# A change to a kernel

A Trainium2 kernel in raw Bass. Each change is traced through the code before it is run; then its result is given, and at the end why.

## The inputs

From the reference program:

~~~python
D_MODEL = 1024
BATCH = 1
SEQ = 2048
DEPTH = 1
DEC_BATCH = 8
DEC_SEQ = 1
PAST_LEN = 16384
PAGE_SIZE = 128
D_MIX = D_MODEL
W_A = D_MIX // 2
W_B = D_MIX - W_A
CHUNK = 128
H_A = 4
P_A = W_A // H_A
GROUP_B = 16
G_B = W_B // GROUP_B
N_STATE = 64
D_IN = 2 * W_A + W_B
N_EXPERTS = 16
N_EXPERT_GROUPS = 4
EXPERTS_PER_GROUP = N_EXPERTS // N_EXPERT_GROUPS
TOP_K = 2
D_FF_EXPERT = D_MODEL // 4
DEEPNORM_ALPHA = (2 * DEPTH) ** 0.25
DEEPNORM_BETA = (8 * DEPTH) ** -0.25
LN_EPS = 1e-5
DT_MIN = 1e-3
DT_MAX = 1e-1
kernel_name = "hymba_gmlp_s5_sharedrouter_moe_step"
~~~

The reference program's inputs, by name, type and shape:

~~~text
x_prompt: float32 [1, 2048, 1024]
x_sample: float32 [8, 1, 1024]
state_ssm_re: float32 [1, 8, 32, 64]
state_ssm_im: float32 [1, 8, 32, 64]
w_in: float32 [1, 1024, 1536]
w_out: float32 [1, 1024, 1024]
ln_v_g: float32 [1, 512]
ln_v_b: float32 [1, 512]
w_s: float32 [1, 4, 128, 128]
b_s: float32 [1, 4, 128]
ssm_a_re: float32 [1, 32, 64]
ssm_a_im: float32 [1, 32, 64]
ssm_log_dt: float32 [1, 32]
ssm_b_re: float32 [1, 32, 64, 16]
ssm_b_im: float32 [1, 32, 64, 16]
ssm_c_re: float32 [1, 32, 16, 64]
ssm_c_im: float32 [1, 32, 16, 64]
ssm_d: float32 [1, 32, 16]
w_glu: float32 [1, 32, 16, 16]
b_glu: float32 [1, 32, 16]
ln1_g: float32 [1, 1024]
ln1_b: float32 [1, 1024]
ln2_g: float32 [1, 1024]
ln2_b: float32 [1, 1024]
w_router: float32 [1024, 16]
router_bias: float32 [16]
w_gate: float32 [1, 16, 1024, 256]
w_up: float32 [1, 16, 1024, 256]
w_down: float32 [1, 16, 256, 1024]
~~~

## The kernel

This version passes the check below. Parts that the changes do not touch are left out, as marked.

~~~python
from contextlib import ExitStack, contextmanager
import concourse.bass as bass
from concourse import mybir
P = 128
F32 = mybir.dt.float32
I32 = mybir.dt.int32
F32R = mybir.dt.float32r
HIGH = -4096
PARTS = ((0, 0), (0, 1), (1, 0))
U32 = mybir.dt.uint32
ACT = mybir.ActivationFunctionType
ALU = mybir.AluOpType
# ... lines 13 to 15 left out
SEQ = 2048
NS = 8
WA = 512
FT = WA // P
HA = 4
G, Q, N = 32, 16, 64
PAIRS = G // 2
L = 16
HALF = L // 2
K = SEQ // L
SUP = 512
NSUP = SEQ // SUP
KS = SUP // L
CH = SEQ // P
# ... lines 30 to 37 left out
class Place:
    END = 229344
    def __init__(self, nc, at):
        self.nc, self.at = nc, at
    def __call__(self, name, shape, dt=F32):
        size = 4
        for n in shape[1:]:
            size *= n
        assert self.at + size <= self.END, f"{name} ends at {self.at + size}"
        tensor = self.nc.alloc_sbuf_tensor_at(name, shape, dt, offset=self.at)
        self.at += -(-size // 32) * 32
        return tensor
class Chain:
    def __init__(self, engine, sem):
        self.engine, self.sem, self.n, self.base = engine, sem, 0, None
# ... lines 53 to 58 left out
    def mark(self, instruction):
        instruction.then_inc(self.sem, 1)
        self.n += 1
    def settle(self):
        self.engine.wait_ge(self.sem, self.value())
    def enter(self, i, per):
        self.before, self.per = self.n, per
        self.base, self.n = i * per + self.before, 0
    def leave(self, times):
        assert self.n == self.per, f"{self.n} steps an iteration, not {self.per}"
        self.base, self.n = None, self.before + times * self.per
def hybrid_step(nc, a, o):
    ctx = ExitStack()
    with ctx, nc.allow_non_contiguous_dma(reason="small parameters are laid out by state"):
        KB = 1024
        keep = Place(nc, 17408)
        def sb(name, shape, dt=F32, where=keep):
            return where(name, shape, dt)
        held = []
        def phase_sem(name):
            held.append(nc.alloc_semaphore(name))
            return held[-1]
        def sems(names):
            return [phase_sem(n) for n in names.split()]
        @contextmanager
        def phase():
            with ExitStack() as ph:
                yield ph
            nc.clear_and_free_semaphores(held)
            held.clear()
# ... lines 89 to 95 stand in the diff
        XH = 2 * P
        NH = SEQ // XH
        xt_dram = [dram(f"x_turned_{n}", [NH, P, KD * (XH + NS)]) for n in ("high", "low")]
        x1_dram = dram("x1_rows", [SEQ + NS, D])
        wd_dram = [dram(f"w_down_{n}", [E, P, 4 * SUP]) for n in ("high", "low")]
        wd_src = a["w_down"][0].rearrange("e (p k) (h f) -> e p (k h) f", p=P, h=2)
        NUNITS = 4 * E
        acc_dram = dram("acc_rows", [SEQ + NS + 2 * P, D])
        ident = sb("ident", [P, P])
# ... lines 105 to 111 left out
        r16 = sb("r16", [P, PAIRS])
# ... lines 113 to 122 left out
        us = sb("us", [NS, 2, WA])
        us_t = sb("us_t", [P, 2, FT, NS], where=Place(nc, us_at))
        base = keep.at
# ... lines 126 to 140 left out
        ust = sb("ust", [P, 4, L, KS], where=pb)
        v_re, v_im = sb("v_re", [P, 4, L, Q], where=pb), sb("v_im", [P, 4, L, Q], where=pb)
        q_mat = sb("q_mat", [P, 2, 2, L, Q], where=pb)
        s_mat = sb("s_mat", [P, 2, 4 * P], where=pb)
# ... lines 145 to 158 left out
        with phase() as ph:
# ... lines 160 to 162 left out
            pst = ph.enter_context(nc.psum_tensor("pst", [P, 4 * P], F32))
# ... lines 164 to 176 left out
            ust_stored = [phase_sem(f"ust_stored{i}") for i in range(4)]
# ... lines 178 to 180 left out
            SLOTS = {"x2": 30, "x3": 30, "y4": 16, "y5": 20, "y6": 24, "y7": 28}
# ... lines 182 to 187 left out
            AUNITS = len(UNITS)
            wd_ld, wd_st = ({s: phase_sem(f"wd_{k}_{s}") for s in SLOTS} for k in ("in", "stored"))
            wd_high, wd_low = sems("a_wd_high a_wd_low")
# ... lines 191 to 203 left out
            s_stored = [phase_sem(f"s_stored{i}") for i in range(2)]
# ... lines 205 to 208 left out
            def _(sp):
# ... lines 210 to 241 left out
                def units(n):
# ... lines 243 to 247 left out
                    for j, s, m in units_at(n):
# ... lines 249 to 252 left out
                        sp.dma_start(wd_part(s, 0, False), wd_src[j // 4, :, j % 4]).then_inc(wd_ld[s], 16)
                rows_in(4)
                rows_in(5)
                for i in range(NH):
# ... lines 257 to 262 left out
                    for f in range(FT):
                        n = i * FT + f
# ... lines 265 to 275 stand in the diff
                sp.wait_ge(xs_smp, FT)
                sp.dma_start(us_dram.rearrange("(f p) n -> p f n", p=P), us_t[:, 1]).then_inc(k_stored, 16)
# ... lines 278 to 280 left out
                for h in range(2):
                    sp.dma_start(k_dram[h * P:(h + 1) * P, :], k_lag[:, h, :]).then_inc(k_stored, 16)
# ... lines 283 to 289 stand in the diff
                    sp.wait_ge(xt_stored[b], (NH // 2 - 1) * 32)
            @block.gpsimd
            def _(gp):
                gp.memset(ident[:], 0.0).then_inc(id_zero, 1)
                gp.wait_ge(id_zero, 1)
                gp.affine_select(out=ident[:], in_=ident[:], compare_op=ALU.not_equal, fill=1.0, base=0,
                                 pattern=[[-1, P]], channel_multiplier=1).then_inc(id_ready, 1)
                for f in range(FT):
                    part = slice(f * P, (f + 1) * P)
                    gp.wait_ge(w_hi_set, 2 * f + 2)
                    gp.tensor_tensor(w_lo[1][:, :, part], w_raw[1][:, :, part], w_hi[1][:, :, part].bitcast(F32),
                                     ALU.subtract).then_inc(w_lo_pool, 1)
                gp.dma_start(braw[:, 0], bass.AP(tensor=a["ssm_b_re"].tensor, offset=0,
                             ap=[[Q, P], [2 * N * Q, PAIRS], [1, Q]])).then_inc(b_in, 16)
                gp.dma_start(braw[:, 1], bass.AP(tensor=a["ssm_b_im"].tensor, offset=0,
                             ap=[[Q, P], [2 * N * Q, PAIRS], [1, Q]])).then_inc(b_in, 16)
# ... lines 306 to 412 left out
            def _(dve):
# ... lines 414 to 416 left out
                def low(c):
                    i = c // 2
                    for h in range(2):
                        part = (slice(None), slice(4 * h, 4 * h + 4), slice(c % 2 * P, (c % 2 + 1) * P))
                        dve.wait_ge(x_hi_set, 2 * c + h + 1)
                        v.tensor_tensor(xt[1][i % 2][part], tp[h][:, :].rearrange("p (k n) -> p k n", k=4),
                                        xt[0][i % 2][part].bitcast(F32), ALU.subtract).then_inc(x_lo_set, 1)
                def w_low(f):
                    part = slice(f * P, (f + 1) * P)
                    dve.wait_ge(w_hi_set, 2 * f + 1)
                    v.tensor_tensor(w_lo[0][:, :, part], w_raw[0][:, :, part], w_hi[0][:, :, part].bitcast(F32),
                                    ALU.subtract).then_inc(w_lo_dve, 1)
# ... lines 429 to 435 stand in the diff
                                  pxs[f % 2][:, 0:XH].rearrange("p (k j) -> p k j", j=L)).then_inc(xs_out, 1)
                    for j, s, m in units_at(i * FT + f, 2):
                        dve.wait_ge(wd_high, j + 1)
                        v.tensor_tensor(wd_part(s, 0, True), wd_part(s, 0, False), wd_part(s, 1, True).bitcast(F32),
                                        ALU.subtract).then_inc(wd_low, 1)
# ... lines 441 to 599 left out
            def _(pe):
# ... lines 601 to 613 left out
                def one(i, f, w):
# ... lines 615 to 620 left out
                    cols = XH + NS if i == NH - 1 else XH
# ... lines 622 to 635 left out
                def pair_mats(pair):
                    f = pair % 4
                    pe.wait_ge(v_ready, 2 * pair + 2)
                    if pair:
                        pe.wait_ge(st_out, pair)
                    for h in range(2):
                        for m, vm in enumerate((v_re, v_im)):
                            win = vm[:, f].rearrange("p d q -> p (d q)")[:, h * P:(h + 1) * P]
                            mm = t.transpose(pst[:, (2 * h + m) * P:(2 * h + m + 1) * P], win, ident[:])
                    mm.then_inc(st_prod, 1)
                    if pair == 0:
                        pe.wait_ge(cq_ready, 1)
                    else:
                        pe.wait_ge(kv_out, pair)
                    for h in range(2):
                        for m, (vm, cm) in enumerate(((v_re, cb_re), (v_im, cb_im))):
                            win = vm[:, f].rearrange("p d q -> p (d q)")[:, h * P:(h + 1) * P]
                            mm = t.matmul(pkv[:, h, :], win, cm[:, pair].rearrange("p h q -> p (h q)"),
# ... lines 654 to 700 left out
                for _ in range(26):
                    t.matmul(tp[0][:, 0:P], ident[:], ident[:], start=True, stop=True)
        pc = Place(nc, base + 16 * KB)
        cos_k, sin_k = sb("cos_k", [P, PAIRS, K], where=pc), sb("sin_k", [P, PAIRS, K], where=pc)
        us1 = sb("us1", [P, G, NS], where=Place(nc, Place.END - G * NS * 4))
        toep = sb("toep", [P, L, WA], where=pc)
# ... lines 707 to 726 stand in the diff
            bs_row = sb("bs_row", [P, HA, P], where=pt)
            gate_b = bs_row
            ones = sb("ones", [P, P], where=pt)
            g_col, b_col = sb("g_col", [P, HA], where=pt), sb("b_col", [P, HA], where=pt)
            vg = sb("vg", [P, 4, WA], where=pt)
            vn = sb("vn", [P, 4, WA], where=pt)
# ... lines 733 to 768 left out
            BUNITS = 3
            u_at = Place(nc, base + 117 * KB)
            wd_raw = [sb(f"wd_raw{s}", [P, SUP], where=Place(nc, u_at.at + s * 4 * KB)) for s in range(3)]
            wd_lo = [sb(f"wd_lo{s}", [P, SUP], F32R, where=Place(nc, u_at.at + s * 4 * KB)) for s in range(3)]
            wd_hi = [sb(f"wd_hi{s}", [P, SUP], F32R, where=Place(nc, u_at.at + s * 4 * KB + 2 * KB)) for s in range(3)]
            assert pl.at <= u_at.at
            wd_ld, wd_st = ([phase_sem(f"b_wd_{k}{s}") for s in range(3)] for k in ("in", "stored"))
            wd_high, wd_low = sems("b_wd_high b_wd_low")
            block = ph.enter_context(nc.Block())
            @block.sync
            def _(sp):
# ... lines 780 to 786 left out
                sp.dma_start(gs_row, bass.AP(tensor=a["ln_v_g"].tensor, offset=0, ap=[[0, NS], [1, WA]])).then_inc(smp_in, 16)
                sp.dma_start(bs8[:], bass.AP(tensor=a["ln_v_b"].tensor, offset=0, ap=[[0, NS], [1, WA]])).then_inc(smp_in, 16)
                sp.dma_start(g_col[:], bass.AP(tensor=a["ln_v_g"].tensor, offset=0, ap=[[1, P], [P, HA]])).then_inc(col_in, 16)
                sp.dma_start(b_col[:], bass.AP(tensor=a["ln_v_b"].tensor, offset=0, ap=[[1, P], [P, HA]])).then_inc(col_in, 16)
# ... lines 791 to 799 stand in the diff
                    for h, part in enumerate((wd_hi[j % 3], wd_lo[j % 3])):
                        sp.dma_start(wd_dram[h][u // 4, :, u % 4 * SUP:(u % 4 + 1) * SUP], part[:].bitcast(F32)).then_inc(wd_st[j % 3], 16)
                def unit_in(j):
                    u = AUNITS + j
                    sp.dma_start(wd_raw[j % 3][:], wd_src[u // 4, :, u % 4]).then_inc(wd_ld[j % 3], 16)
# ... lines 805 to 815 left out
                sp.dma_start(o["v_sample"][0, :, 0, :], vs[:]).then_inc(vs_stored, 16)
                sp.wait_ge(us_in, 16)
# ... lines 818 to 824 stand in the diff
            def _(gp):
                gp.memset(us1[:], 0.0).then_inc(us_zero, 1)
# ... lines 827 to 982 left out
            def _(pe):
# ... lines 984 to 991 left out
                for c in range(CH + LAG):
# ... lines 993 to 1002 left out
                    if c < CH:
# ... lines 1004 to 1007 left out
                        for k in range(KD):
                            for x, w in PARTS:
                                lhs = xv[x][c // 2 % 2][:, k, c % 2 * P:(c % 2 + 1) * P]
# ... lines 1011 to 1028 left out
        yb = sb("yb", [P, CH, FT, P], where=Place(nc, base + 64 * KB))
# ... lines 1030 to 1033 left out
        with phase() as ph:
            assert ps_.at <= base + 128 * KB
            ps_ = Place(nc, base)
            smat = sq[:, :, 0, :].rearrange("p s (h r c) -> p s h r c", h=2, r=2)
            qmat = sq[:, :, 1, :].rearrange("p s (r c) -> p s r c", r=2)
            SG = 4
            CUNITS, FIRST_C, CS = PAIRS // 2, AUNITS + BUNITS, 2
# ... lines 1041 to 1051 stand in the diff
            ts_at = ps_.at
            ts = sb("ts", [P, 4, PAIRS, NS], where=ps_)
            ys_row = sb("ys_row", [NS, WA], where=ps_)
            assert ps_.at <= base + 16 * KB
            fin = sb("fin", [P, 2, PAIRS], where=pt)
# ... lines 1057 to 1063 left out
            wd_raw, wd_lo, wd_hi = ([sb(f"c_wd_{n}{s}", [P, SUP], dt, where=Place(nc, at[s])) for s in range(CS)]
# ... lines 1065 to 1069 left out
            d8 = k_lag[0:NS, 1, :]
            yts = sb("yts", [P, 2, FT, NS], where=pt)
            pst = [ph.enter_context(nc.psum_tensor(f"p_state{i}", [P, 2, P + NS], F32)) for i in range(2)]
# ... lines 1073 to 1082 stand in the diff
            wd_ld, wd_st = ([phase_sem(f"c_wd_{k}{s}") for s in range(CS)] for k in ("in", "stored"))
            wd_high, wd_low, wg_ld, wg_high, wg_low = sems("c_wd_high c_wd_low g_wd_in g_wd_high g_wd_low")
            QUADS = PAIRS // 4
            psy = py[0][0][0:NS].rearrange("p g j q -> p (g j q)")
            block = ph.enter_context(nc.Block())
# ... lines 1088 to 1102 stand in the diff
                sp.wait_ge(y_prod, PAIRS)
                sp.dma_start(w_out[:], a["w_out"][0].rearrange("(k p) n -> p k n", p=P)).then_inc(w_out_in, 16)
                sp.wait_ge(fin_copied, 1)
# ... lines 1106 to 1116 left out
            def _(gp):
# ... lines 1118 to 1127 left out
                gp.affine_select(out=wbd, in_=wbd, compare_op=ALU.is_ge, fill=0.0, base=Q - 1,
                                 pattern=[[0, FT], [Q, 8], [0, Q]], channel_multiplier=-1).then_inc(wg_set, 1)
# ... lines 1130 to 1134 left out
                for n in range(CUNITS):
                    j, s = FIRST_C + n, n % CS
                    if n >= CS:
                        piece_out(n - CS)
                        gp.wait_ge(wd_st[s], n // CS * 32)
                    gp.dma_start(wd_raw[s][:], wd_src[j // 4, :, j % 4]).then_inc(wd_ld[s], 16)
                for n in range(CUNITS - CS, CUNITS):
                    piece_out(n)
                for s in range(CS):
# ... lines 1144 to 1164 stand in the diff
                    act.wait_ge(glu_prod, n + 1)
                    if n >= SG:
                        act.wait_ge(glu_set, n - SG + 1)
                    nc.scalar.activation(sg[:, n % SG, :], pgl[n % 2], ACT.Sigmoid, bias=bglu[:, n // 4:n // 4 + 1]).then_inc(glu_sig, 1)
                def round_pieces(ns):
                    act.wait_ge(wg_ld, GUNITS * 16)
                    for n in ns:
                        nc.scalar.copy(wg_hi[n][:], wg_raw[n][:]).then_inc(wg_high, 1)
# ... lines 1173 to 1176 left out
                nc.scalar.activation(mixs[:, 1, :], ys_row[:, 0:WA], ACT.Gelu_apprx_tanh).then_inc(ys_gelu, 1)
# ... lines 1178 to 1181 left out
                nc.scalar.copy(yts[:, 0], pst[1][:, 0, 0:FT * NS].rearrange("p (f s) -> p f s", s=NS)).then_inc(ys_copied, 1)
# ... lines 1183 to 1190 left out
                act.wait_ge(w_out_in, 16)
            @block.vector
            def _(dve):
                v = nc.vector
                ch = Chain(dve, cdch)
# ... lines 1196 to 1245 stand in the diff
                    dve.wait_ge(glu_sig, n + 1)
                    part = yb[:, n % 4 * 4:n % 4 * 4 + 4, n // 4, :]
# ... lines 1248 to 1254 stand in the diff
                    dve.wait_ge(h0_set, 1)
                    sh = [P, PAIRS, NS]
                    lr, li = (x[:, 1, :].unsqueeze(2).broadcast_to(sh) for x in (p_re, p_im))
                    for k, (x, y) in enumerate([(lr, h0[:, 0]), (li, h0[:, 1]), (lr, h0[:, 1]), (li, h0[:, 0])]):
                        ch.mark(v.tensor_tensor(ts[:, k], x, y, ALU.mult))
                    ch.settle()
                    ch.mark(v.tensor_tensor(ts[:, 0], ts[:, 0], ts[:, 1], ALU.subtract))
                    ch.mark(v.tensor_tensor(ts[:, 2], ts[:, 2], ts[:, 3], ALU.add))
                    ch.settle()
                    v.tensor_tensor(h0[:, 0], ts[:, 0], bus[:, 0], ALU.add).then_inc(hs_set, 1)
                    v.tensor_tensor(h0[:, 1], ts[:, 2], bus[:, 1], ALU.add).then_inc(hs_set, 1)
                def state_rows(n):
                    dve.wait_ge(st_turned, n + 1)
                    v.tensor_copy(h_rows[:, n // 4, (n % 4) * 512:(n % 4 + 1) * 512],
                                  ptr[n % 2][0:NS].rearrange("p a b -> p (a b)")).then_inc(st_copied, 1)
# ... lines 1270 to 1278 left out
                for n in range(8):
                    glu(7 + n)
                    state_rows(n)
                    if n in (3, 6):
                        for k in range(n // 6 * 2, n // 6 * 2 + 2):
                            dve.wait_ge(wg_high, k + 1)
                            v.tensor_tensor(wg_lo[k][:], wg_raw[k][:], wg_hi[k][:].bitcast(F32), ALU.subtract).then_inc(wg_low, 1)
                glu(15)
                dve.wait_ge(gs_sig, FT)
                v.tensor_tensor(mixs_t[:, FT:KD, :], yts[:, 0], yts[:, 1], ALU.mult).then_inc(mix_set, 1)
# ... lines 1289 to 1348 stand in the diff
                    f = n // 4
                    t.matmul(pgl[n % 2], wbd[:, f].rearrange("p g q -> p (g q)"), yb[:, n % 4 * 4:n % 4 * 4 + 4, f, :],
                             start=True, stop=True).then_inc(glu_prod, 1)
                def carried_in():
                    pe.wait_ge(h0_in, 32)
                    flat = ptr[1][:, :, :].rearrange("p a b -> p (a b)")
# ... lines 1355 to 1359 left out
                def sample_out():
                    pe.wait_ge(hs_set, 2)
                    for c in range(PAIRS):
                        dst = psy[:, c * 2 * Q:(c + 1) * 2 * Q]
                        t.matmul(dst, h0[:, 0, c, :], cb_re[:, c].rearrange("p h q -> p (h q)"), start=True, stop=False)
                        mm = t.matmul(dst, h0[:, 1, c, :], cb_im[:, c].rearrange("p h q -> p (h q)"), start=False, stop=True)
                    mm.then_inc(ys_prod, 1)
                def state_rows(n):
                    if n >= 2:
                        pe.wait_ge(st_copied, n - 1)
                    for c in range(4):
# ... lines 1371 to 1378 stand in the diff
                sample_out()
                glu(6)
                pe.wait_ge(fin_copied, 1)
                def sample_gate_in():
                    pe.wait_ge(ys_gelu, 1)
                    for f in range(FT):
                        mm = t.transpose(pst[1][:, 0, f * NS:(f + 1) * NS], mixs[:, 1, f * P:(f + 1) * P], ident[0:NS, 0:NS])
                    mm.then_inc(ys_turned, 1)
                def sample_gate():
                    pe.wait_ge(ys_copied, 1)
                    for f in range(FT):
                        mm = t.matmul(pst[1][:, 0, 64 + f * NS:64 + (f + 1) * NS], wbd[:, f].rearrange("p g q -> p (g q)"),
                                      yts[:, 0, f, :], start=True, stop=True)
                    mm.then_inc(gs_prod, 1)
                for n in range(8):
                    glu(7 + n)
                    state_rows(n)
                    if n == 2:
                        sample_gate_in()
# ... lines 1398 to 1404 stand in the diff
        BIG = 1e30
        ROWS = SEQ + NS
        NT = (2 * ROWS + E * (P - 1)) // P
        GS = 4
# ... lines 1409 to 1424 left out
        with phase() as ph:
# ... lines 1426 to 1459 left out
            ptr = [ph.enter_context(nc.psum_tensor(f"p_x1t{i}", [P, 4, P], F32)) for i in range(2)]
# ... lines 1461 to 1468 left out
            wd_ld, wd_st = ([phase_sem(f"d_wd_{k}{i}") for i in range(2)] for k in ("in", "stored"))
            wd_high, wd_low = sems("d_wd_high d_wd_low")
# ... lines 1471 to 1493 left out
            def _(sp):
# ... lines 1495 to 1503 left out
                def stores(p, b):
                    rows = bass.ds(p * P - P, P)
# ... lines 1506 to 1515 left out
                for n in range(2):
                    rows = slice(SEQ + NS + n * P, SEQ + NS + n * P + P)
# ... lines 1518 to 1610 left out
            def _(act):
# ... lines 1612 to 1628 left out
                def parts(p, n=P):
# ... lines 1630 to 1675 left out
            def _(dve):
# ... lines 1677 to 1723 left out
                def residual(c, b, half, n=P):
                    dve.wait_ge(z_in[b], (half + 1) * 16)
                    dve.wait_ge(o_prod, c + 1)
                    for m in range(2):
                        cols = slice(m * SUP, (m + 1) * SUP)
# ... lines 1729 to 1858 left out
        with phase() as ph:
# ... lines 1860 to 1881 left out
            gi, si = sb("gi", [P, GS], U32, where=late), sb("si", [P, 2], U32, where=late)
# ... lines 1883 to 1893 left out
            rows = Place(nc, base + 35 * KB)
            g2_row, b2_row = sb("g2_row", [P, D], where=rows), sb("b2_row", [P, D], where=rows)
            rows = Place(nc, base + 32 * KB)
# ... lines 1897 to 1901 left out
            rows = Place(nc, ya_at)
# ... lines 1903 to 1914 left out
            rows = Place(nc, zi_at)
# ... lines 1916 to 2094 left out
            def _(dve):
# ... lines 2096 to 2185 left out
                def step(i, b, begun=2, last=False):
                    if not last:
                        slot = dve.value_load(tab[0:1, 2, bass.ds(i, 1)], min_val=0, max_val=1)
# ... lines 2189 to 2214 left out
                fin = Chain(dve, fdch)
# ... lines 2216 to 2245 left out
            def _(act):
# ... lines 2247 to 2261 left out
                def regs(i):
                    slot = act.value_load(tab[0:1, 2, bass.ds(i, 1)], min_val=0, max_val=1)
# ... lines 2264 to 2275 left out
                def step(i, b, begun=2, last=False):
                    if not last:
                        slot, ready = regs(i)
# ... lines 2279 to 2362 left out
            def _(pe):
# ... lines 2364 to 2394 left out
                def gate_up(i, b, first, between):
                    slot = pe.value_load(tab[0:1, 0, bass.ds(i, 1)], min_val=0, max_val=1)
# ... lines 2397 to 2480 left out
~~~

## The check

Each version is built for the chip and then run in the instruction-level simulator with its race detector on. The run must end, and the outputs must be finite and agree with the reference within bounds. A version can fail by a data race, a semaphore race, a deadlock, NaN or inf, wrong values, a read of memory that it has not written, or a refusal by the build. The simulator fills memory that was never written with NaN and refuses most reads of bytes that still belong to an earlier tile.

## Change 1, to the kernel above

~~~diff
--- before.py
+++ after.py
@@ -89,7 +89,7 @@
             nc.all_engine_barrier()
         def dram(name, shape, dt=F32):
             return nc.dram_tensor(name, shape, dt).ap()
-        u_dram = dram("u_blocks", [WA, L, K])
+        u_dram = dram("u_blocks", [2, WA, HALF, K])
         us_dram = dram("u_sample", [WA, NS])
         sq_dram = dram("sq_mats", [PAIRS, P, 2, 4 * P])
         k_dram = dram("k_lags", [(L + HALF - 1) * Q, WA])
@@ -265,11 +265,13 @@
                         if i % 2:
                             sp.wait_ge(xs_out, n + 1)
                             s = i // 2
-                            sp.dma_start(u_dram[f * P:(f + 1) * P, :, s * KS:(s + 1) * KS], ust[:, f]).then_inc(ust_stored[f], 16)
+                            for h in range(2):
+                                sp.dma_start(u_dram[h, f * P:(f + 1) * P, :, s * KS:(s + 1) * KS],
+                                             ust[:, f, h * HALF:(h + 1) * HALF]).then_inc(ust_stored[f], 16)
                         if n >= LATE:
                             pair = n - LATE
                             sp.wait_ge(st_out, pair + 1)
-                            sp.dma_start(sq_dram[pair, :, 0, :], s_mat[:, pair % 2, :]).then_inc(s_stored[pair % 2], 16)
+                            sp.dma_start(sq_dram[pair, :, 0, :].rearrange("(q d) c -> d q c", d=HALF), s_mat[:, pair % 2, :]).then_inc(s_stored[pair % 2], 16)
                         if i and f % 2 and 2 * i + 4 + f // 2 < CH:
                             rows_in(2 * i + 4 + f // 2)
                         units(n)
@@ -283,7 +285,7 @@
                 sp.wait_ge(k_stored, 48)
                 sp.wait_ge(k_zeroed, 16)
                 for f in range(FT):
-                    sp.wait_ge(ust_stored[f], NSUP * 16)
+                    sp.wait_ge(ust_stored[f], NSUP * 32)
                 for b in range(2):
                     sp.wait_ge(s_stored[b], PAIRS // 2 * 16)
                     sp.wait_ge(q_stored[b], PAIRS // 2 * 16)
@@ -429,7 +431,7 @@
                 def xs_tile(i, f):
                     dve.wait_ge(xs_prod, i * FT + f + 1)
                     if i % 2 == 0 and i:
-                        dve.wait_ge(ust_stored[f], i // 2 * 16)
+                        dve.wait_ge(ust_stored[f], i // 2 * 32)
                     if i == NH - 1:
                         v.tensor_copy(us_t[:, 1, f, :], pxs[f % 2][:, XH:XH + NS]).then_inc(xs_smp, 1)
                     v.tensor_copy(ust[:, f, :, i % 2 * (KS // 2):(i % 2 + 1) * (KS // 2)].rearrange("p j k -> p k j"),
@@ -707,20 +709,20 @@
         PS = 4
         assert pc.at == base + 64 * KB
         ps_ = Place(nc, base + 96 * KB)
-        umat = sb("umat", [P, PS, 2, 2, K + NS], where=ps_)
+        umat = sb("umat", [P, PS, 2, 2, K], where=ps_)
         sq = sb("sq", [P, PS, 2, 4 * P], where=ps_)
         sq_end = ps_.at
         out_stored = nc.alloc_semaphore("state_rows_stored")
         wg_stored = nc.alloc_semaphore("gate_pieces_stored")
-        pair_in = [nc.alloc_semaphore(f"pair_in{i}") for i in range(PS)]
-        def u_view(pair, h, g):
-            return u_dram[bass.ds((pair * 2 + g) * Q, Q), h * HALF:(h + 1) * HALF, :].rearrange("q j k -> j q k")
-        def load(sp, pair, b):
+        us_in_pair, q_in_pair = ([nc.alloc_semaphore(f"{n}_in_pair{i}") for i in range(PS)] for n in ("us", "q"))
+        def load_us(sp, pair):
+            b = pair % PS
             for h in range(2):
-                for g in range(2):
-                    sp.dma_start(umat[:, b, h, g, 0:K], u_view(pair, h, g)).then_inc(pair_in[b], 16)
-            sp.dma_start(umat[:, b, 1, :, K:K + NS], us1[:, bass.ds(pair * 2, 2), :]).then_inc(pair_in[b], 16)
-            sp.dma_start(sq[:, b], sq_dram[pair]).then_inc(pair_in[b], 16)
+                sp.dma_start(umat[:, b, :, h, :],
+                             u_dram[h, pair * 2 * Q:(pair * 2 + 2) * Q].rearrange("(g q) j k -> (q j) g k", g=2)).then_inc(us_in_pair[b], 16)
+            sp.dma_start(sq[:, b, 0], sq_dram[pair, :, 0, :]).then_inc(us_in_pair[b], 16)
+        def load_q(sp, pair):
+            sp.dma_start(sq[:, pair % PS, 1], sq_dram[pair, :, 1, :]).then_inc(q_in_pair[pair % PS], 16)
         with phase() as ph:
             pt = Place(nc, base + 129 * KB)
             wst = sb("wst", [P, HA, P], where=pt)
@@ -791,9 +793,9 @@
                 sp.dma_start(w00[:, 0, :], bass.AP(tensor=a["w_s"].tensor, offset=0, ap=[[0, NS], [P * P, HA]])).then_inc(smp_in, 16)
                 sp.dma_start(w00[:, 1, :], bass.AP(tensor=a["b_s"].tensor, offset=0, ap=[[0, NS], [P, HA]])).then_inc(smp_in, 16)
                 sp.wait_ge(us_zero, 1)
-                sp.dma_start(us1[P - Q:P], us_dram.rearrange("(g q) n -> q g n", q=Q)).then_inc(us_in, 16)
+                sp.dma_start(us1[HALF - 1:P:HALF], us_dram.rearrange("(g q) n -> q g n", q=Q)).then_inc(us_in, 16)
                 for j in range(L):
-                    sp.dma_start(toep[:, j, :], k_dram[(L - 1 - j) * Q:(L - 1 - j) * Q + P, :]).then_inc(toep_in, 16)
+                    sp.dma_start(toep[:, j, :], k_dram[(L - 1 - j) * Q:(L - 1 - j) * Q + P, :].rearrange("(d q) c -> q d c", q=Q)).then_inc(toep_in, 16)
                 def unit_out(j):
                     sp.wait_ge(wd_low, j + 1)
                     u = AUNITS + j
@@ -818,7 +820,9 @@
                 sp.wait_ge(tables_set, 1)
                 sp.wait_ge(v_prod, CH)
                 for p in range(2):
-                    load(sp, p, p)
+                    load_us(sp, p)
+                for p in range(2):
+                    load_q(sp, p)
                 sp.wait_ge(vs_stored, 16)
                 sp.wait_ge(toep_in, L * 16)
             @block.gpsimd
@@ -1041,11 +1045,10 @@
             GUNITS, FIRST_G = 4, FIRST_C + CUNITS
             hst = sb("hst", [P, 2, 2, K + 1], where=ps_)
             pt = Place(nc, base + 128 * KB)
-            ytok = sb("ytok", [P, L, 8, Q], where=pt)
+            ytok = [sb(f"ytok{i}", [P, L, 8, Q], where=Place(nc, at)) for i, at in enumerate((pt.at, ps_.at))]
+            rot = sb("rot", [P, 16, K], where=Place(nc, base + 136 * KB))
             pt.at = base + 144 * KB
             h_rows = sb("h_rows", [NS, 2, G * N], where=Place(nc, base + 128 * KB))
-            rot = sb("rot", [P, 8, K], where=pt)
-            sg_at = ps_.at
             sg = sb("sg", [P, SG, SUP], where=ps_)
             bus = sb("bus", [P, 2, PAIRS, NS], where=pt)
             h0 = sb("h0", [P, 2, PAIRS, NS], where=ps_)
@@ -1073,10 +1076,10 @@
             py = [[ph.enter_context(nc.psum_tensor(f"p_y{i}{g}", [P, 2, L, Q], F32)) for g in range(2)] for i in range(2)]
             ptr = [ph.enter_context(nc.psum_tensor(f"p_turn{i}", [P, 4, P], F32)) for i in range(2)]
             pgl = [py[1][g][:].rearrange("p g j q -> p (g j q)") for g in range(2)]
-            (wg_in, wg_set, col_in, s_prod, y_prod, w_rot, h_set, bus_set, y_gelu, y_turned, yb_set,
+            (wg_in, wg_set, col_in, s_prod, t_prod, y_prod, s_read, w_rot, scanned, w_back, yb_dve, h_set,  y_gelu, y_turned, yb_set,
              glu_prod, glu_sig, glu_set, cdch, h0_in, h0_turned, h0_set, hs_set, ys_prod, ys_set, ys_gelu, ys_turned,
              ys_copied, gs_prod, gs_sig, mix_set, st_turned, st_copied, fin_set, fin_turned,
-             fin_copied, v_zero, w_out_in) = sems("""wg_in wg_set c_col_in s_prod y_prod w_rot h_set bus_set
+             fin_copied, v_zero, w_out_in) = sems("""wg_in wg_set c_col_in s_prod t_prod y_prod s_read w_rot scanned w_back yb_dve h_set
              y_gelu y_turned yb_set glu_prod glu_sig glu_set cdch h0_in h0_turned h0_set hs_set ys_prod ys_set ys_gelu
              ys_turned ys_copied gs_prod gs_sig mix_set st_turned st_copied fin_set fin_turned fin_copied
              v_zero w_out_in""")
@@ -1088,15 +1091,17 @@
             @block.sync
             def _(sp):
                 for p in range(2, PS):
-                    load(sp, p, p)
-                with sp.Fori(0, PAIRS // PS - 1) as i:
-                    for b in range(PS):
-                        sp.wait_ge(y_prod, i * PS + b + 1)
-                        load(sp, i * PS + PS + b, b)
-                sp.wait_ge(y_turned, 4 * QUADS)
+                    load_us(sp, p)
+                    load_q(sp, p)
+                for p in range(PS, PAIRS):
+                    sp.wait_ge(t_prod, p - PS + 1)
+                    load_us(sp, p)
+                    sp.wait_ge(y_prod, p - PS + 1)
+                    load_q(sp, p)
+                sp.wait_ge(y_turned, 4 * QUADS - 4)
+                sp.wait_ge(fin_set, PAIRS)
                 sp.dma_start(h_rows[:, 0, :], a["state_ssm_re"][0].rearrange("s g n -> s (g n)")).then_inc(h0_in, 16)
                 sp.dma_start(h_rows[:, 1, :], a["state_ssm_im"][0].rearrange("s g n -> s (g n)")).then_inc(h0_in, 16)
-                sp.wait_ge(fin_set, 1)
                 for n in range(GUNITS):
                     j = FIRST_G + n
                     sp.dma_start(wg_raw[n][:], wd_src[j // 4, :, j % 4]).then_inc(wg_ld, 16)
@@ -1144,21 +1149,26 @@
                     gp.wait_ge(wd_st[s], CUNITS // CS * 32)
             @block.scalar
             def _(act):
-                def quad(i):
-                    for b in range(4):
-                        act.wait_ge(y_prod, i * 4 + b + 1)
-                        for g in range(2):
-                            nc.scalar.activation(ytok[:, :, 2 * b + g, :], py[b % 2][g][:, 0],
-                                                 ACT.Gelu_apprx_tanh).then_inc(y_gelu, 1)
-                        if b % 2:
-                            act.wait_ge(wd_ld[b // 2], i * 16 + 16)
-                            nc.scalar.copy(wd_hi[b // 2][:], wd_raw[b // 2][:]).then_inc(wd_high, 1)
-                    for j in range(4):
-                        act.wait_ge(y_turned, i * 4 + j + 1)
-                        nc.scalar.copy(yb[:, :, i, :].rearrange("p t (k j) -> p j t k", j=L)[:, 4 * j:4 * j + 4],
-                                       ptr[j % 2][:, :, :].rearrange("p a (t k) -> p a t k", t=CH)).then_inc(yb_set, 1)
-                with act.Fori(0, QUADS) as i:
-                    quad(i)
+                def pair_rows(p):
+                    if p >= 8 and p % 4 == 0:
+                        act.wait_ge(y_turned, p - 4)
+                    act.wait_ge(y_prod, p + 1)
+                    for g in range(2):
+                        nc.scalar.activation(ytok[p // 4 % 2][:, :, 2 * (p % 4) + g, :], py[p % 2][g][:, 0],
+                                             ACT.Gelu_apprx_tanh).then_inc(y_gelu, 1)
+                def rows_back(n):
+                    act.wait_ge(y_turned, n + 1)
+                    nc.scalar.copy(yb[:, :, n // 4, :].rearrange("p t (k j) -> p j t k", j=L)[:, 4 * (n % 4):4 * (n % 4) + 4],
+                                   ptr[n % 2][:, :, :].rearrange("p a (t k) -> p a t k", t=CH)).then_inc(yb_set, 1)
+                for p in range(PAIRS):
+                    if p >= 4:
+                        rows_back(p - 4)
+                    pair_rows(p)
+                    if p % 2 == 0:
+                        act.wait_ge(wd_ld[p // 2 % CS], p // 4 * 16 + 16)
+                        nc.scalar.copy(wd_hi[p // 2 % CS][:], wd_raw[p // 2 % CS][:]).then_inc(wd_high, 1)
+                for n in (PAIRS - 4, PAIRS - 2):
+                    rows_back(n)
                 act.wait_ge(col_in, 32)
                 nc.scalar.activation(table[:], bglu[:, 0:1], ACT.Sigmoid)
                 def gate(n):
@@ -1196,50 +1206,57 @@
                 for b in range(2):
                     ch.mark(v.memset(hst[:, b, :, 0:1], 0.0))
                 ch.settle()
-                def scan_pair(pair, b, first):
-                    dve.wait_ge(s_prod, pair + 1)
+                def rotate(pair, parts):
                     c, s = cos_k[:, pair, :], sin_k[:, pair, :]
-                    sr, si = pst[b][:, 0, 0:K], pst[b][:, 1, 0:K]
-                    t = [rot[:, k, :] for k in range(8)]
-                    for k, (x, y) in enumerate([(c, sr), (s, si), (c, si), (s, sr)]):
-                        ch.mark(v.tensor_tensor(t[k], x, y, ALU.mult))
-                    v.tensor_copy(bus[:, :, pair, :], pst[b][:, :, K:K + NS]).then_inc(bus_set, 1)
-                    ch.settle()
-                    ch.mark(v.tensor_tensor(t[4], t[0], t[1], ALU.add))
-                    v.tensor_tensor(t[5], t[2], t[3], ALU.subtract).then_inc(w_rot, 1)
-                    ch.settle()
-                    dve.wait_ge(w_rot, pair + 1)
-                    decay = r16[:, pair:pair + 1] if isinstance(pair, int) else r16[:, bass.ds(pair, 1)]
-                    decay = decay.broadcast_to([P, K])
-                    ch.mark(v.tensor_tensor_scan(t[6], decay, t[4], 0.0, ALU.mult, ALU.add))
-                    ch.mark(v.tensor_tensor_scan(t[7], decay, t[5], 0.0, ALU.mult, ALU.add))
-                    ch.settle()
-                    for k, (x, y) in enumerate([(c, t[6]), (s, t[7]), (c, t[7]), (s, t[6])]):
-                        ch.mark(v.tensor_tensor(t[k], x, y, ALU.mult))
-                    ch.settle()
-                    if not first:
-                        dve.wait_ge(y_prod, pair - 1)
-                    ch.mark(v.tensor_tensor(hst[:, b, 0, 1:K + 1], t[0], t[1], ALU.subtract))
-                    v.tensor_tensor(hst[:, b, 1, 1:K + 1], t[2], t[3], ALU.add).then_inc(h_set, 1)
-                    ch.settle()
-                    dve.wait_ge(h_set, pair + 1)
-                    fp = fin[:, :, pair:pair + 1] if isinstance(pair, int) else fin[:, :, bass.ds(pair, 1)]
-                    ch(v.tensor_copy(fp, hst[:, b, :, K:K + 1]))
-                def piece_low(n, s):
+                    sr, si = pst[pair % 2][:, 0, 0:K], pst[pair % 2][:, 1, 0:K]
+                    if 0 in parts:
+                        dve.wait_ge(s_prod, pair + 1)
+                    for k in parts:
+                        x, y = ((c, sr), (s, si), (c, si), (s, sr))[k]
+                        v.tensor_tensor(rot[:, pair % 2 * 4 + k, :], x, y, ALU.mult).then_inc(s_read, 1)
+                    if 3 in parts:
+                        v.tensor_copy(bus[:, :, pair, :], pst[pair % 2][:, :, K:K + NS]).then_inc(s_read, 1)
+                def last_state(pair):
+                    dve.wait_ge(h_set, 2 * pair + 2)
+                    v.tensor_copy(fin[:, :, pair:pair + 1], hst[:, pair % 2, :, K:K + 1]).then_inc(fin_set, 1)
+                def piece_low(n):
+                    s = n % CS
                     dve.wait_ge(wd_high, n + 1)
                     v.tensor_tensor(wd_lo[s][:], wd_raw[s][:], wd_hi[s][:].bitcast(F32), ALU.subtract).then_inc(wd_low, 1)
-                for b in range(4):
-                    scan_pair(b, b % 2, b < 2)
-                piece_low(0, 0)
-                with dve.Fori(1, QUADS) as i:
-                    ch.enter(i - 1, 52)
-                    for b in range(4):
-                        scan_pair(i * 4 + b, b % 2, False)
-                        if b % 2:
-                            piece_low(i * 2 - 1 + b // 2, (b // 2 + 1) % 2)
-                    ch.leave(QUADS - 1)
-                piece_low(CUNITS - 1, 1)
-                v.memset(rot[:, 0, :], 0.0).then_inc(fin_set, 1)
+                rotate(0, range(4))
+                for p in range(PAIRS):
+                    t = [rot[:, p % 2 * 4 + k, :] for k in range(4)]
+                    turned_in, sums, back = ([rot[:, k0 + k, :] for k in range(n)] for k0, n in ((8, 2), (10, 2), (12, 4)))
+                    c, s = cos_k[:, p, :], sin_k[:, p, :]
+                    dve.wait_ge(s_read, 5 * p + 5)
+                    v.tensor_tensor(turned_in[0], t[0], t[1], ALU.add).then_inc(w_rot, 1)
+                    v.tensor_tensor(turned_in[1], t[2], t[3], ALU.subtract).then_inc(w_rot, 1)
+                    if p + 1 < PAIRS:
+                        rotate(p + 1, (0, 1))
+                    decay = r16[:, p:p + 1].broadcast_to([P, K])
+                    dve.wait_ge(w_rot, 2 * p + 2)
+                    for m in range(2):
+                        v.tensor_tensor_scan(sums[m], decay, turned_in[m], 0.0, ALU.mult, ALU.add).then_inc(scanned, 1)
+                    if p + 1 < PAIRS:
+                        rotate(p + 1, (2, 3))
+                    if p:
+                        last_state(p - 1)
+                    dve.wait_ge(scanned, 2 * p + 2)
+                    for k, (x, y) in enumerate([(c, sums[0]), (s, sums[1]), (c, sums[1]), (s, sums[0])]):
+                        v.tensor_tensor(back[k], x, y, ALU.mult).then_inc(w_back, 1)
+                    if p >= 2 and p % 2 == 0:
+                        piece_low(p // 2 - 1)
+                    dve.wait_ge(w_back, 4 * p + 4)
+                    if p >= 2:
+                        dve.wait_ge(y_prod, p - 1)
+                    v.tensor_tensor(hst[:, p % 2, 0, 1:K + 1], back[0], back[1], ALU.subtract).then_inc(h_set, 1)
+                    v.tensor_tensor(hst[:, p % 2, 1, 1:K + 1], back[2], back[3], ALU.add).then_inc(h_set, 1)
+                piece_low(CUNITS - 1)
+                last_state(PAIRS - 1)
+                for n in (PAIRS - 3, PAIRS - 1):
+                    dve.wait_ge(y_turned, n + 1)
+                    v.tensor_copy(yb[:, :, n // 4, :].rearrange("p t (k j) -> p j t k", j=L)[:, 4 * (n % 4):4 * (n % 4) + 4],
+                                  ptr[n % 2][:, :, :].rearrange("p a (t k) -> p a t k", t=CH)).then_inc(yb_dve, 1)
                 dve.wait_ge(fin_turned, 1)
                 v.tensor_copy(fin_t[:], ptr[0][0:PAIRS, 0:2, :]).then_inc(fin_copied, 1)
                 def glu(n):
@@ -1248,7 +1265,7 @@
                     v.tensor_tensor(part, part, sg[:, n % SG, :].rearrange("p (t n) -> p t n", n=P), ALU.mult).then_inc(glu_set, 1)
                 def carried():
                     dve.wait_ge(wd_st[1], CUNITS // CS * 32)
-                    dve.wait_ge(bus_set, PAIRS)
+                    dve.wait_ge(s_read, 5 * PAIRS)
                     dve.wait_ge(h0_turned, 1)
                     v.tensor_copy(h0[:], ptr[1][:, :, :].rearrange("p a b -> p (a b)")[:, 0:2 * PAIRS * NS]
                                   .rearrange("p (r c s) -> p r c s", r=2, c=PAIRS)).then_inc(h0_set, 1)
@@ -1289,60 +1306,63 @@
             @block.tensor
             def _(pe):
                 t = nc.tensor
-                def states(pair, slot, first, count):
-                    b = slot % 2
-                    pe.wait_ge(pair_in[slot], count * 96)
-                    if not first:
-                        pe.wait_ge(w_rot, pair - 1)
-                        pe.wait_ge(bus_set, pair - 1)
+                def states(pair):
+                    slot = pair % PS
+                    pe.wait_ge(us_in_pair[slot], pair // PS * 48 + 48)
+                    if pair >= 2:
+                        pe.wait_ge(s_read, 5 * pair - 5)
                     for r in range(2):
                         lhs = [[smat[:, slot, h, r, g * N:(g + 1) * N] for h in range(2)] for g in range(2)]
-                        dst = [pst[b][g * N:(g + 1) * N, r, :] for g in range(2)]
+                        dst = [pst[pair % 2][g * N:(g + 1) * N, r, :] for g in range(2)]
                         for h in range(2):
                             for g in range(2):
-                                t.matmul(dst[g][:, 0:K], lhs[g][h], umat[:, slot, h, g, 0:K], start=(h == 0), stop=(h == 1))
+                                t.matmul(dst[g][:, 0:K], lhs[g][h], umat[:, slot, g, h, :], start=(h == 0), stop=(h == 1))
                         for g in range(2):
-                            mm = t.matmul(dst[g][:, K:K + NS], lhs[g][1], umat[:, slot, 1, g, K:K + NS], start=True, stop=True)
+                            mm = t.matmul(dst[g][:, K:K + NS], lhs[g][1], us1[:, pair * 2 + g, :], start=True, stop=True)
                     mm.then_inc(s_prod, 1)
-                def outputs(pair, slot, first):
-                    b = slot % 2
-                    if not first:
+                def lags(pair):
+                    slot = pair % PS
+                    if pair >= 2:
                         pe.wait_ge(y_gelu, pair * 2 - 2)
                     for g in range(2):
-                        dst = py[b][g][:, 0]
-                        col = (pair * 2 + g) * Q
-                        t.matmul(dst, umat[:, slot, 0, g, 0:K], toep[:, :, bass.ds(col, Q)], start=True, stop=False)
-                        t.matmul(dst[:, HALF:L, :], umat[:, slot, 1, g, 0:K], toep[:, 0:HALF, bass.ds(col, Q)],
-                                 start=False, stop=False)
-                    pe.wait_ge(h_set, pair + 1)
+                        dst = py[pair % 2][g][:, 0]
+                        cols = slice((pair * 2 + g) * Q, (pair * 2 + g + 1) * Q)
+                        t.matmul(dst, umat[:, slot, g, 0, :], toep[:, :, cols], start=True, stop=False)
+                        mm = t.matmul(dst[:, HALF:L, :], umat[:, slot, g, 1, :], toep[:, 0:HALF, cols], start=False, stop=False)
+                    mm.then_inc(t_prod, 1)
+                def carried_states(pair):
+                    slot = pair % PS
+                    pe.wait_ge(q_in_pair[slot], pair // PS * 16 + 16)
+                    pe.wait_ge(h_set, 2 * pair + 2)
                     for r in range(2):
                         for g in range(2):
                             rows = slice(g * N, (g + 1) * N)
-                            mm = t.matmul(py[b][g][:, 0].rearrange("p j q -> p (j q)"), hst[rows, b, r, 0:K],
+                            mm = t.matmul(py[pair % 2][g][:, 0].rearrange("p j q -> p (j q)"), hst[rows, pair % 2, r, 0:K],
                                           qmat[rows, slot, r, :], start=False, stop=(r == 1))
                     mm.then_inc(y_prod, 1)
-                def quad(i, first, last):
-                    for b in range(4):
-                        if not (last and b == 3):
-                            states(i * 4 + b + 1, (b + 1) % PS, first and b == 0, i + (b + 1) // PS + 1)
-                        outputs(i * 4 + b, b, first and b < 2)
-                    pe.wait_ge(y_gelu, i * 8 + 8)
-                    for j in range(L):
-                        if j % 4 == 0 and not (first and j < 8):
-                            pe.wait_ge(yb_set, i * 4 + j // 4 - 1)
-                        mm = t.transpose(ptr[j // 4 % 2][:, j % 4, :], ytok[:, j].rearrange("p g q -> p (g q)"), ident[:])
-                        if j % 4 == 3:
-                            mm.then_inc(y_turned, 1)
-                states(0, 0, True, 1)
-                quad(0, True, False)
-                with pe.Fori(1, QUADS - 1) as i:
-                    quad(i, False, False)
-                quad(QUADS - 1, False, True)
-                pe.wait_ge(fin_set, 1)
-                pe.wait_ge(yb_set, 4 * QUADS)
-                for r in range(2):
-                    mm = t.transpose(ptr[0][0:PAIRS, r, :], fin[:, r, :], ident[:])
-                mm.then_inc(fin_turned, 1)
+                def rows_turned(n):
+                    if n % 4 == 0:
+                        pe.wait_ge(y_gelu, n * 2 + 8)
+                    for j in range(4):
+                        mm = t.transpose(ptr[n % 2][:, j, :], ytok[n // 4 % 2][:, 4 * (n % 4) + j].rearrange("p g q -> p (g q)"), ident[:])
+                    mm.then_inc(y_turned, 1)
+                states(0)
+                states(1)
+                for p in range(PAIRS):
+                    lags(p)
+                    if p + 2 < PAIRS:
+                        states(p + 2)
+                    if p >= 4:
+                        if p >= 6:
+                            pe.wait_ge(yb_set, p - 5)
+                        rows_turned(p - 4)
+                    carried_states(p)
+                for n in range(PAIRS - 4, PAIRS):
+                    if n < PAIRS - 1:
+                        pe.wait_ge(yb_set, n - 1)
+                    else:
+                        pe.wait_ge(yb_dve, 1)
+                    rows_turned(n)
                 def glu(n):
                     if n >= 2:
                         pe.wait_ge(glu_sig, n - 1)
@@ -1371,8 +1391,15 @@
                         mm = t.transpose(ptr[n % 2][0:NS, c, :], h0[:, n // 4, (n % 4) * 4 + c, :], ident[:])
                     mm.then_inc(st_turned, 1)
                 pe.wait_ge(wg_set, 3)
+                pe.wait_ge(yb_set, PAIRS - 4)
                 for n in range(3):
                     glu(n)
+                pe.wait_ge(fin_set, PAIRS)
+                pe.wait_ge(yb_set, PAIRS - 2)
+                pe.wait_ge(yb_dve, 2)
+                for r in range(2):
+                    mm = t.transpose(ptr[0][0:PAIRS, r, :], fin[:, r, :], ident[:])
+                mm.then_inc(fin_turned, 1)
                 carried_in()
                 for n in range(3, 6):
                     glu(n)
@@ -1398,7 +1425,7 @@
                     if n == 5:
                         sample_gate()
                 glu(15)
-                pe.wait_ge(bus_set, PAIRS)
+                pe.wait_ge(s_read, 5 * PAIRS)
                 for _ in range(26):
                     t.matmul(pst[0][:, 0, 0:P], ident[:], ident[:], start=True, stop=True)
         TILES = CH + 1
~~~

### Trace

1. Hunks in order.
- `u_dram` becomes `[2, WA, HALF, K]`.
- The `ust` store splits in two over h, so `ust_stored[f]` rises by 32 per block. Both its waits change.
- The `sq_dram` S half is stored with rows permuted to (q d).
- `umat` becomes `[P, PS, g, h, K]` without sample columns.
- `pair_in` splits into `us_in_pair` and `q_in_pair`.
- `us1` rows and `toep` rows are permuted.
- `ytok` gets two buffers, the second at `ps_.at`. `rot` has 16 rows at base+136 KB, and `sg_at` goes.
- New semaphores: `t_prod`, `s_read`, `scanned`, `w_back`, `yb_dve`.
- The sync, scalar, vector and tensor loops of phase C are unrolled and pipelined.
- The `fin` transposes move behind glu 0 to 2.

2. Do the permuted rows agree? `"(g q) j k -> (q j) g k"` has q stride 8K and j stride K, so it merges into 128 rows, row = 8q+j. `s_mat` row 16d+q goes to DRAM row 8q+d. `toep` source `"(d q) c -> q d c"` puts position d, channel q in row 8q+d. `us1[HALF-1:P:HALF]` takes partitions 7, 15, ..., 127, which are 16 rows 8q+7: the last position of half 1, as rows 112+q were before. All four operands contract over the same order. The Q half has states on its rows and keeps its order.

3. `ust` waits: super-block s gives 2 x 16. At i=2 the vector engine waits 32, at i=6 it waits 96, and the end waits 4 x 32 = 128. The next pair of stores waits for `xs_out`, whose copies follow the vector wait, so no later increment can fill an earlier count.

4. Slot reuse in `umat` and `sq`. `load_us(p)` waits `t_prod` p-3, the end of lags(p-4). States(p-4) is earlier on the tensor queue, and the Trainium skill's TensorE page says matmuls complete in program order. `load_q(p)` waits `y_prod` p-3, after carried_states(p-4). The PE waits 48 per trip (three DMAs) and 16 per trip: pair 0 is 48/16, pair 6 is 96/32, pair 15 is 192/64. These counts are met exactly, and no load of the next trip starts before the former wait has passed. The `load_us` loads for p+2 need only `t_prod` p-1 and, from the q load before them, `y_prod` p-2. No cycle arises.

5. PE now reads `us1` directly. It is zeroed, then filled after `us_zero`; sync waits `us_in` 16 in phase B, and the phase ends before C. The former code also read it in C up to pair 15. The operand is fp32 on 128 partitions, legal as a moving operand.

6. PSUM. Bytes per partition are 1088 for each `pst`, 2048 for each of four `py`, 2048 for each of two `ptr`: eight banks. states(p+2) waits `s_read` 5p+5, covering four products and the `bus` copy of pair p. lags(p) waits `y_gelu` 2p-2, both gelus of pair p-2. Between lags(p) and carried_states(p) the PE writes `pst` and `ptr`, not `py[p%2]`, so the start flag of another group cannot clear its bits. The two g groups in `pst` lie in different quadrants.

7. Vector hazards, by hand.
- p=0: `rotate(0)` gives s_read 5, the wait is 5. Rows 8 and 9 are written, w_rot 2 awaited, scans write 10 and 11, scanned 2 awaited, rows 12 to 15 written, w_back 4 awaited, `hst[0]` written.
- p=1: rows 8, 9 are rewritten after scanned 2. Rows 0 and 1 are rewritten for pair 2 after w_rot 2. Rows 10, 11 are rewritten after w_back 4. Rows 12 to 15 are rewritten after `last_state(0)` waited h_set 2.
- p=2: `hst[0]` waits `y_prod` 1. Its reader `last_state(0)` is also an earlier instruction on the same strict FIFO, with the later `w_back` results awaited before the write.
- p=15: s_read 80, w_rot 32, scanned 32, w_back 64, h_set 32. Every read after a write has a wait.

8. Transpose ring. rows_turned(n) at p=n+4 waits `yb_set` n-1, the copy of n-2. At the tail n=12 waits 11, n=13 waits 12, n=14 waits 13, and n=15 waits `yb_dve` 1, the vector copy of n=13. Scalar copies 0 to 11, 12, 14 make 14; vector makes 2. The PE later waits 14 and 2 before `fin` enters `ptr[0]` and `carried_in` enters `ptr[1]`.

9. Could the loop lock? At p=4 the PE waits `y_gelu` 8, pair 3, whose `y_prod` 4 is done. Scalar at p=4 waits `y_turned` 1, which precedes carried_states(4). At p=8 scalar waits `y_turned` 4, from PE p=7. `piece_low(n)` at vector p=2n+2 needs scalar p=2n, which needs `y_prod` 2n+1, already supplied with h_set. The vector pieces are n=0..6 plus 7, eight in all. glu(2) waits `glu_sig` 1, which the first gate supplies without the vector engine. No cycle is seen.

10. Overlays. `ytok[1]` and `sg` share base+2080 to base+10272. The first `sg` write waits `glu_prod`, issued after rows_turned(15), so the old reads are finished. `h_rows` covers 128 to 144 KB, that is `ytok[0]` and `rot`. `y_turned` 12 ends quad 2, the last user of `ytok[0]`; `fin_set` 16 follows h_set 32, the last read of `rot`. Both are awaited before the DMA.

11. `wg_raw` is loaded after `fin_set` 16 but no longer after `y_turned` 16. Its addresses, and those of the `wd` slots, are in left-out lines. A 32 KB `w_out` still waits `y_prod` 16. Tables are last read before h_set 32, so placement there would be covered. Whether left-out lines name `sg_at` is not visible.

12. `glu(0)` writes `py[1][0]` after `y_gelu` 32 was awaited, and reads channel block 0 after `yb_set` 12. Later blocks follow the waits of 14 and 2. The `fin` transposes wait 16. Semaphore names and tuple order match.

13. No printed access is left open. The riskiest new one is `h_rows` landing on `ytok[0]` and `rot` while quad 3 is still being turned. It is closed by `sp.wait_ge(y_turned, 4 * QUADS - 4)` with `sp.wait_ge(fin_set, PAIRS)`. The remaining risk is an address in left-out lines, which would show as a race. The forecast is a pass.

Verdict before the run: it passes the check (chance of passing: 83 in 100).

### Result

The version passed the check. It also gave the right result on a Trainium2 chip.

## Why change 1 passed

A near version was refused by the build:

~~~text
AssertionError: matmul: the stationary operand (lhsT) lowers to [[1024, 128], [1, 16], [16, 8]], which must be a [K, M] pattern with exactly one free dimension (got 3 dims including the partition dim); slice or rearrange lhsT so its free dims merge (the compiler back end: "RHS AP can only have one free dimension")
  line 2505, in kernel: hybrid_step(nc, a, o)
  line 601, in hybrid_step: @block.tensor
  line 696, in _: pair_mats(i * FT + f - LATE)
  line 646, in pair_mats: mm = t.transpose(pst[:, (2 * h + m) * P:(2 * h + m + 1) * P], win, ident[:])
~~~

From that version to this one:

~~~diff
--- before.py
+++ after.py
@@ -272,5 +272,5 @@
                             pair = n - LATE
                             sp.wait_ge(st_out, pair + 1)
-                            sp.dma_start(sq_dram[pair, :, 0, :], s_mat[:, pair % 2, :]).then_inc(s_stored[pair % 2], 16)
+                            sp.dma_start(sq_dram[pair, :, 0, :].rearrange("(q d) c -> d q c", d=HALF), s_mat[:, pair % 2, :]).then_inc(s_stored[pair % 2], 16)
                         if i and f % 2 and 2 * i + 4 + f // 2 < CH:
                             rows_in(2 * i + 4 + f // 2)
@@ -643,5 +643,5 @@
                     for h in range(2):
                         for m, vm in enumerate((v_re, v_im)):
-                            win = vm[:, f, h * HALF:(h + 1) * HALF, :].rearrange("p d q -> p q d")
+                            win = vm[:, f].rearrange("p d q -> p (d q)")[:, h * P:(h + 1) * P]
                             mm = t.transpose(pst[:, (2 * h + m) * P:(2 * h + m + 1) * P], win, ident[:])
                     mm.then_inc(st_prod, 1)
~~~

The change reorders the 128 contraction rows from position-major (16d+q) to channel-major (8q+d), and every operand of those sums must follow. The easiest place to break is the S half, whose rows come out of a PE transpose.

The near version reordered the window: `vm[:, f, h * HALF:(h + 1) * HALF, :].rearrange("p d q -> p q d")`. The message shows it as `[[1024, 128], [1, 16], [16, 8]]`. The free dims have steps 1 and 16 and do not merge, and the message requires "exactly one free dimension" for the stationary operand. That rule comes from the message.

The passing version keeps `vm[:, f].rearrange("p d q -> p (d q)")[:, h * P:(h + 1) * P]`, one contiguous run of 128. It reorders at the store instead, with `sq_dram[pair, :, 0, :].rearrange("(q d) c -> d q c", d=HALF)`: `s_mat` row 16d+q lands in DRAM row 8q+d. The other operands agree: `"(g q) j k -> (q j) g k"` for `umat`, `"(d q) c -> q d c"` for `toep`, `us1[HALF-1:P:HALF]` for the sample rows 8q+7.

Keeping the contiguous window with a plain store would leave S in 16d+q order against `umat` in 8q+j. That would likely give wrong values; not run.

The trace in hindsight. Step 2 decided the layout: it followed S, `toep`, `us1` and `u_dram` to one row order, 8q+d. It did not mention the one-free-dimension limit on the transpose window, which the near version broke. The recounts hold: 48 and 16 per trip, `s_read` 80, `w_back` 64, 14 `yb_set` plus 2 `yb_dve`, and base+2080 to base+10272 for `ytok[1]` and `sg`. Step 11 rested on left-out lines for the addresses of `wg_raw` and any use of `sg_at`. The build and the race detector settle both for this version.

To carry over. When a change permutes contraction rows, check that all operands of the sum follow the same order, and that each reordered stationary operand, a transpose's data included, still merges into one free dimension.
